# A change to a kernel

A Trainium2 kernel in Tile. Each change is traced through the code before it is run; then its result is given, and at the end why.

## The inputs

From the reference program:

~~~python
D_MODEL = 2048
BATCH = 1
SEQ = 256
DEPTH = 2
CONV_DIM = D_MODEL // 2
CONV_WIDTH = 31
NSA_HEADS = 16
NSA_HEAD_DIM = 64
NSA_KV_HEADS = 4
NSA_GROUP = NSA_HEADS // NSA_KV_HEADS
N_BRANCH = 3
CMP_LEN = 32
CMP_STRIDE = 16
CMP_HIDDEN = 2 * NSA_HEAD_DIM
SEL_LEN = 64
SEL_TOPK = 16
WINDOW = 512
Q_BLOCK = 128
FORCE_BONUS = 1e3
NEG_INF = -1e30
POOL_WINDOWS = (2, 4, 8, 16)
POOL_GROUPS = len(POOL_WINDOWS)
POOL_DIM = D_MODEL // POOL_GROUPS
D_FF = 4 * D_MODEL
EPS = 1e-6
Q_COLS = NSA_HEADS * NSA_HEAD_DIM
KV_COLS = NSA_KV_HEADS * NSA_HEAD_DIM
GATE_COLS = NSA_HEADS * N_BRANCH
IN_COLS = 2 * CONV_DIM + Q_COLS + 2 * N_BRANCH * KV_COLS + GATE_COLS
N_EVEN = (DEPTH + 1) // 2
N_ODD = DEPTH // 2
kernel_name = "hybrid_conv_nsa_pool_block"
_drawn_inputs = setup_inputs
def setup_inputs(seed: int = 0) -> dict:
    key = jax.random.key(seed)
    ks = jax.random.split(key, 24)
    nrm = lambda k, shape, s: jax.random.normal(k, shape, jnp.float32) * s
    dh = NSA_HEAD_DIM
    return {
        "x": nrm(ks[0], (BATCH, SEQ, D_MODEL), 1.0),
        "mix_norm": 1.0 + nrm(ks[1], (DEPTH, D_MODEL), 0.02),
        "mlp_norm": 1.0 + nrm(ks[2], (DEPTH, D_MODEL), 0.02),
        "w_mlp_in": nrm(ks[3], (DEPTH, D_MODEL, D_FF), D_MODEL ** -0.5),
        "w_mlp_out": nrm(ks[4], (DEPTH, D_FF, D_MODEL), D_FF ** -0.5),
        "w_in": nrm(ks[5], (N_EVEN, D_MODEL, IN_COLS), D_MODEL ** -0.5),
        "w_out": nrm(ks[6], (N_EVEN, D_MODEL, D_MODEL), D_MODEL ** -0.5),
        "conv_w": nrm(ks[7], (N_EVEN, CONV_WIDTH, CONV_DIM), CONV_WIDTH ** -0.5),
        "conv_b": nrm(ks[8], (N_EVEN, CONV_DIM), 0.01),
        "conv_ln_g": 1.0 + nrm(ks[9], (N_EVEN, CONV_DIM), 0.02),
        "conv_ln_b": nrm(ks[10], (N_EVEN, CONV_DIM), 0.01),
        "cmp_pos_k": nrm(ks[11], (N_EVEN, CMP_LEN, dh), 0.1),
        "cmp_pos_v": nrm(ks[12], (N_EVEN, CMP_LEN, dh), 0.1),
        "cmp_k_w1": nrm(ks[13], (N_EVEN, CMP_LEN * dh, CMP_HIDDEN), (CMP_LEN * dh) ** -0.5),
        "cmp_k_w2": nrm(ks[14], (N_EVEN, CMP_HIDDEN, dh), CMP_HIDDEN ** -0.5),
        "cmp_v_w1": nrm(ks[15], (N_EVEN, CMP_LEN * dh, CMP_HIDDEN), (CMP_LEN * dh) ** -0.5),
        "cmp_v_w2": nrm(ks[16], (N_EVEN, CMP_HIDDEN, dh), CMP_HIDDEN ** -0.5),
        "pool_w": nrm(ks[17], (N_ODD, POOL_GROUPS, POOL_DIM, POOL_DIM), POOL_DIM ** -0.5),
        "pool_scale": 1.0 + nrm(ks[18], (N_ODD, D_MODEL), 0.02),
        "final_norm": 1.0 + nrm(ks[19], (D_MODEL,), 0.02),
    }
def setup_inputs(seed=0):
    import zlib
    import numpy as np
    out = dict(_drawn_inputs(seed))
    spreads = {}
    factors = {'mix_norm': 3.814,
     'conv_b': 20.045,
     'conv_ln_g': 22.73,
     'conv_ln_b': 52.198,
     'cmp_pos_k': 8.0,
     'pool_scale': 17.466,
     'final_norm': 8.496,
     'mlp_norm': 7.187,
     'cmp_pos_v': 7.582}
    for name, (base, spread) in spreads.items():
        noise = np.random.default_rng([zlib.crc32(name.encode()), seed]).standard_normal(out[name].shape)
        drawn = base * np.exp(spread * noise) if base else spread * noise
        out[name] = __import__('jax').numpy.asarray(drawn.astype(out[name].dtype))
    for name, factor in factors.items():
        out[name] = (out[name] * factor).astype(out[name].dtype)
    return out
~~~

## The kernel

This version passes the check below. Parts that the changes do not touch are left out, as marked.

~~~python
from contextlib import ExitStack
import numpy as np
import concourse.bass as bass
import concourse.tile as tile
from concourse import mybir
from concourse._compat import with_exitstack
F32 = mybir.dt.float32
F32R = mybir.dt.float32r
AF = mybir.ActivationFunctionType
ALU = mybir.AluOpType
AX = mybir.AxisListType.X
PSUM = bass.MemoryType.PSUM
P = 128
S = 256
D = 2048
FF = 8192
KT = D // P
CONV = 1024
CW = 31
HEADS = 16
DH = 64
NCMP = 15
EPS = 1e-6
NEG = -1e30
AHEAD_DMA = 2
AHEAD_SPLIT = 2
RAW_BUFS = 3
PLAIN = 4
WARM = 2
RHO, SLACK = 0.9, 2.0
W_BUFS = 3
LAST_TAP = (1, 0)
DENSE = 8
O_ORDER = ((0, 0), (1, 0), (0, 1), (1, 1), (2, 0), (2, 1), (3, 0), (3, 1))
V_MIX0, V_MIX1, V_MLP0, V_MLP1, V_CB, V_LNG, V_LNB, V_PK, V_PV, V_PS, V_GF = 0, 16, 32, 48, 64, 72, 80, 88, 104, 120, 136
POOL_W = (2, 4, 8, 16)
class Meter:
    def __init__(self, engine):
        self.engine, self.t = engine, 0.0
    def __getattr__(self, name):
        fn = getattr(self.engine, name)
        def call(*args, **kw):
            n = max(int(np.prod(x.shape[1:])) for x in args if hasattr(x, "shape"))
            self.t += 0.06 + n / 960 + (0.06 if name == "scalar_tensor_tensor" else 0)
            return fn(*args, **kw)
        return call
class Weights:
    def __init__(self, nc, vector, pool, src, n):
        self.vector = vector
        self.nc, self.pool, self.src, self.n = nc, pool, src, n
        self.raw, self.parts = {}, {}
        self.loaded = self.split = self.used = 0
        self.done, self.cut, self.lead, self.work, self.hold = 0.0, 2, 0, self.pieces(), True
    def load(self, pieces=1):
        t = self.pool.tile([P, D], F32, tag="raw", bufs=RAW_BUFS, name="wraw")
        u, n = self.loaded, D // pieces
        self.raw[u] = t
        self.loaded += 1
        for i in range(pieces):
            self.nc.sync.dma_start(t[:, i * n:(i + 1) * n], self.src[u, :, i * n:(i + 1) * n])
            yield
    def load_to(self, k):
        while self.loaded <= min(k, self.n - 1):
            for _ in self.load():
                pass
    def pieces(self):
        nc = self.nc
        while self.split < self.n:
            if self.split >= PLAIN:
                raw = self.raw.pop(self.split)
                hi = self.pool.tile([P, D], F32R, tag="whi", bufs=W_BUFS, name="whi")
                lo = self.pool.tile([P, D], F32R, tag="wlo", bufs=W_BUFS, name="wlo")
                self.parts[self.split] = (hi, lo)
                cut = self.cut
                for h in range(cut):
                    c = slice(h * (D // cut), (h + 1) * (D // cut))
                    nc.scalar.activation(hi[:, c], raw[:, c], AF.Copy)
                    self.done = (h + 0.5) / cut
                    yield
                    self.vector.tensor_sub(lo[:, c], raw[:, c], hi[:, c].bitcast(F32))
                    self.done = (h + 1) / cut
                    if h < cut - 1:
                        yield
            self.split += 1
            self.done = 0.0
            yield
    def advance(self, k):
        while not self.hold and self.split < self.n and self.split + self.done < k:
            next(self.work)
    def quarter(self, q):
        self.advance(self.used + AHEAD_SPLIT - 1 + (q + 1) / 4)
    def next(self, k=4):
        u = self.used
        self.used += 1
        self.load_to(u + AHEAD_SPLIT + AHEAD_DMA)
        self.advance(u + AHEAD_SPLIT + self.lead)
        parts = (self.raw.pop(u),) if u < PLAIN else self.parts.pop(u)
        return [t.rearrange("p (k f) -> p k f", k=k) for t in parts]
@with_exitstack
def trunk(ctx: ExitStack, tc: tile.TileContext, a: dict, out: bass.AP, dump: dict | None = None):
    nc = tc.nc
    dump = dump or {}
    ctx.enter_context(tc.manual_schedule())
    const = ctx.enter_context(tc.tile_pool(name="const", bufs=1, side="left"))
    wpool = ctx.enter_context(tc.tile_pool(name="wpool", bufs=1, side="left"))
    act = ctx.enter_context(tc.tile_pool(name="act", bufs=1, side="left"))
    vector = Meter(nc.vector)
    pe = [0.0]
    def mm(out, w, x, **kw):
        n = int(np.prod(x.shape[1:]))
        pe[0] += max(4 * n / 2400, 0.214) if x.dtype == F32 else max(n / 2400 + 0.0025, 0.107)
        nc.tensor.matmul(out, w, x, **kw)
    W = Weights(nc, vector, wpool, a["ws"], a["ws"].shape[0])
    xraw = act.tile([P, KT, S], F32, tag="xr", bufs=1, name="xraw")
    vec = const.tile([P, a["vec"].shape[1]], F32, name="vec")
    nc.scalar.dma_start(vec, a["vec"])
    first = [W.load(4), W.load(4)]
    for j in range(4):
        nc.sync.dma_start(xraw[:, 4 * j:4 * j + 4], a["xT"][:, 4 * j:4 * j + 4])
        for f in first:
            next(f)
    for f in first:
        next(f, None)
    W.load_to(RAW_BUFS - 1)
    ident = const.tile([P, P], F32, name="ident")
    nc.scalar.dma_start(ident, a["ident"])
    identr = const.tile([P, P], F32R, name="identr")
    neg_half = const.tile([P, 2], F32, name="neg_half")
    vector.memset(neg_half, -0.5)
    nc.scalar.activation(const.tile([P, 2], F32, name="table"), neg_half, AF.Square)
    onesm = const.tile([P, P], F32, name="onesm")
    vector.memset(onesm, 1.0 / CONV)
    def rms(ss, scale=1.0 / D):
        ms = const.tile([P, 2], F32, tag="ms", bufs=2, name="ms")
        vector.tensor_scalar(ms, ss, scale, EPS, op0=ALU.mult, op1=ALU.add)
        r = const.tile([P, 2], F32, tag="r", bufs=2, name="r")
        nc.gpsimd.tensor_tensor(r, ms, neg_half, op=ALU.pow)
        return r
    def transpose(out, src):
        n = src.shape[0]
        pe[0] += 0.218
        nc.tensor.transpose(out, src, ident[0:n, 0:n])
    def split_evac(hi, lo, src):
        nc.scalar.activation(hi, src, AF.Copy)
        vector.tensor_sub(lo, src, hi.bitcast(F32))
    xT = [None] * 4
    x = None
    def split_x_tiles(dts, g0):
        for dt in dts:
            if dt % 4 == 0:
                xT[dt // 4] = act.tile([P, 4, 512], F32R, tag="xT", bufs=4, name="xT")
            nc.scalar.activation(xT[dt // 4][:, dt % 4, 0:256], x[:, dt], AF.Copy, scale=vec[:, g0 + dt:g0 + dt + 1])
        for dt in dts:
            t = xT[dt // 4][:, dt % 4]
            vector.scalar_tensor_tensor(t[:, 256:512], x[:, dt], vec[:, g0 + dt:g0 + dt + 1], t[:, 0:256].bitcast(F32),
                                        op0=ALU.mult, op1=ALU.subtract)
    with ExitStack() as mx:
        mix = mx.enter_context(tc.tile_pool(name="mix", bufs=1, side="right", reuse_waits="tile"))
        ps1 = mx.enter_context(ExitStack())
        ps = ps1.enter_context(tc.tile_pool(name="ps1", bufs=1, space=PSUM, reuse_waits="tile"))
        def acc1(n=256, dt=F32):
            return ps.tile([P, 512], dt, tag="acc", bufs=8, name="acc")[:, 0:n]
        zeros = mix.tile([P, 512], F32, tag="p", bufs=3, name="zeros")
        vector.memset(zeros, 0.0)
        for _ in range(WARM):
            mm(acc1(512), onesm, zeros, start=True, stop=True)
        def token_sum(src, out):
            for tok in range(2):
                mm(out[:, tok:tok + 1], src[:, tok * P:(tok + 1) * P], onesm[:, 0:1], start=(tok == 0), stop=True,
                   skip_group_check=True)
        def to_rows(src, t, out):
            for tok in range(2):
                transpose(t[:, tok * P:(tok + 1) * P], src[:, tok:tok + 1].to_broadcast([P, P]))
            nc.scalar.activation(out, t, AF.Copy)
        x32 = [mix.tile([P, 8, S], F32, tag="q8", bufs=2, name="x32") for _ in range(2)]
        sqt = mix.tile([P, 2, 4, S], F32, tag="e8", bufs=1, name="sq", padded_shape=[P, 2, 5, S])
        sq = [sqt[:, i] for i in range(2)]
        for j in range(4):
            xj = xraw[:, 4 * j:4 * j + 4]
            for dt in range(4 * j, 4 * j + 4):
                nc.scalar.activation(x32[j // 2][:, dt % 8], xraw[:, dt], AF.Copy,
                                     scale=vec[:, V_MIX0 + dt:V_MIX0 + dt + 1])
            vector.tensor_mul(sq[min(j, 1)], xj, xj)
            if j:
                vector.tensor_add(sq[0], sq[0], sq[1])
        for n in (2, 1):
            vector.tensor_add(sq[0][:, 0:n], sq[0][:, 0:n], sq[0][:, n:2 * n])
        nc.scalar.activation(identr, ident, AF.Copy)
        r0 = const.tile([P, 2], F32, name="r0")
        rbc = mix.tile([P, S], F32, name="rbc")
        pss = acc1(2)
        def start_steps():
            yield lambda: (token_sum(sq[0][:, 0], pss), vector.tensor_copy(r0, rms(pss, CONV / D)))
            yield lambda: (to_rows(r0, acc1(), rbc), split_x())
        def split_x():
            lo = []
            for j in range(4):
                xn = xraw[:, 4 * j:4 * j + 4]
                vector.tensor_tensor(xn, x32[j // 2][:, 4 * (j % 2):4 * (j % 2) + 4],
                                        rbc[:, None].to_broadcast([P, 4, 256]), op=ALU.mult)
                t = act.tile([P, 4, 512], F32R, tag="xT", bufs=4, name="xT")
                nc.scalar.activation(t[:, :, 0:256], xn, AF.Copy)
                lo.append(lambda t=t, xn=xn: vector.tensor_sub(t[:, :, 256:512], xn, t[:, :, 0:256].bitcast(F32)))
                if j:
                    lo.pop(0)()
                xT[j] = t
            lo.pop(0)()
            W.hold = False
        cw = const.tile([P, 8, CW], F32, name="cw")
        nc.scalar.dma_start(cw, a["cw"])
        conv = None
        steps = [lambda: None] * 2 + list(start_steps())
        def pump(all=False):
            nonlocal conv
            while conv is not None and (all or vector.t < RHO * pe[0] + SLACK):
                what = next(conv, "end")
                if what == "end":
                    conv = None
                elif what == "wait":
                    return
        def beside(q):
            W.quarter(q)
            pump()
            if steps:
                steps.pop(0)()
        ln_steps = []
        def unit_cols(*accs):
            ws = [W.next(16) for _ in accs]
            for u in range(4):
                X = xT[u]
                for acc, w in zip(accs, ws):
                    for k in range(4):
                        kk_ = 4 * u + k
                        st, sp = kk_ == 0, kk_ == 15
                        if len(w) == 1:
                            mm(acc, w[0][:, kk_], x32[kk_ // 8][:, kk_ % 8], start=st, stop=sp)
                        else:
                            hi, lo = w
                            mm(acc, hi[:, kk_], X[:, k, 0:256], start=st, stop=False)
                            mm(acc, hi[:, kk_], X[:, k, 256:512], start=False, stop=False)
                            mm(acc, lo[:, kk_], X[:, k, 0:256], start=False, stop=sp)
                beside(u)
        def mm3_toks(acc, X, k, hi, lo, tok, first, last):
            xh, xl = X[:, k, tok * P:(tok + 1) * P], X[:, k, 256 + tok * P:256 + (tok + 1) * P]
            mm(acc, xh, hi, start=first, stop=False)
            mm(acc, xh, lo, start=False, stop=False)
            mm(acc, xl, hi, start=False, stop=last)
        csum = mix.tile([P, S], F32, name="csum")
        def conv_ops():
            for c0 in range(0, 8, 2):
                while c0 + 1 >= conv_ready:
                    yield "wait"
                for j in range(CW):
                    for ct in (c0, c0 + 1):
                        o, w = cacc[:, ct], cw[:, ct, j:j + 1]
                        if j == 0:
                            vector.tensor_scalar(o, cin[:, ct, 0:256], w, vec[:, V_CB + ct:V_CB + ct + 1],
                                                    op0=ALU.mult, op1=ALU.add)
                        else:
                            vector.scalar_tensor_tensor(o, cin[:, ct, j:j + 256], w, o, op0=ALU.mult, op1=ALU.add)
                        yield
                if c0 == 0:
                    vector.tensor_add(csum, cacc[:, 0], cacc[:, 1])
                else:
                    for ct in (c0, c0 + 1):
                        vector.tensor_add(csum, csum, cacc[:, ct])
                        yield
        conv = conv_ops()
        def glu(g, late_g, a, late_a, out):
            sg = mix.tile([P, 256], F32, tag="row", bufs=4, name="sg")
            if late_g:
                vector.tensor_mul(sg, g, rbc)
            nc.scalar.activation(sg, sg if late_g else g, AF.Sigmoid)
            if late_a:
                vector.tensor_mul(sg, sg, rbc)
            vector.tensor_mul(out, a, sg)
        conv_ready = 0
        g0, a0 = acc1(), acc1()
        unit_cols(g0, a0)
        for ct in range(1, 8):
            g, a_ = acc1(), acc1()
            late = [W.used + i < PLAIN for i in range(2)]
            unit_cols(g)
            if ct == 1:
                ctile = act.tile([P, 8 * 286 + 8 * 256], F32, tag="xr", bufs=1, name="ctile")
                cin = ctile[:, 0:8 * 286].rearrange("p (c t) -> p c t", c=8)
                cacc = ctile[:, 8 * 286:].rearrange("p (c t) -> p c t", c=8)
                nc.gpsimd.memset(cin[:, :, 0:30], 0.0)
                glu(g0, True, a0, True, cin[:, 0, 30:286])
            unit_cols(a_)
            glu(g, late[0], a_, late[1], cin[:, ct, 30:286])
            conv_ready = ct + 1
        w1 = []
        for i in range(2):
            t = mix.tile([P, KT, P], F32, tag="q8", bufs=2, name="w1")
            nc.gpsimd.dma_start(t, a["cmp_w1"][i])
            w1.append(t)
        w2 = const.tile([P, 2, P], F32, name="w2")
        nc.gpsimd.dma_start(w2, a["cmp_w2"])
        wgl = []
        for i in range(2):
            t = mix.tile([P, 512], F32, tag="tt", bufs=3, name="wgl")[:, 0:384]
            nc.gpsimd.dma_start(t, a["wgl"][:, i * 384:(i + 1) * 384])
            wgl.append(t.rearrange("p (k f) -> p k f", k=8))
        kk = mix.tile([P, 2, 5, 256], F32, tag="e8", bufs=1, name="kk")
        nc.gpsimd.memset(kk[:, :, 4], 0.0)
        for pr, v0 in enumerate((V_PK, V_PV)):
            nc.scalar.activation(kk[:, pr, 4, 0:32:2], vec[:, v0:v0 + 16], AF.Copy)
        for pr in range(2):
            for i in range(2):
                acc = acc1()
                unit_cols(acc)
                for s in range(2):
                    src = acc[64 * s:64 * s + 64]
                    nc.scalar.activation(kk[0:64, pr, 2 * i + s], src, AF.Copy)
                    nc.scalar.activation(kk[64:128, pr, 2 * i + s, 0:255], src[:, 1:256], AF.Copy)
        kk2 = mix.tile([P, 2, 2, 2, 256], F32R, name="kk2")
        klo = mix.tile([P, 2, 2, 256], F32R, name="klo")
        v = mix.tile([P, 2, 2, 256], F32, name="v")
        def keys_values(br):
            for i in range(2):
                acc = acc1()
                unit_cols(acc)
                hi = mix.tile([P, 256], F32R, tag="row", bufs=4, name="khi")
                split_evac(hi, klo[:, i, br], acc)
                for h in range(2):
                    for o in range(2):
                        nc.scalar.activation(kk2[64 * o:64 * o + 64, i, h, br], hi[64 * h:64 * h + 64].bitcast(F32), AF.Copy)
            accs = [acc1() for _ in range(2)]
            for u in range(2):
                hi, lo = W.next(8)
                for tok in range(2):
                    for k in range(8):
                        mm3_toks(accs[tok], xT[2 * u + k // 4], k % 4, hi[:, k], lo[:, k], tok,
                                 u == 0 and k == 0, u == 1 and k == 7)
                        if k % 4 == 3:
                            beside(2 * tok + k // 4)
            for tok in range(2):
                nc.scalar.activation(v[:, br, tok], accs[tok], AF.Copy)
        hid = mix.tile([P, 2, 4, 16], F32, name="hid")
        wg = [None]
        def hidden_steps(i):
            pc = []
            def product(k0):
                if k0 == 0:
                    pc.append(acc1(75))
                for k in range(k0, k0 + 4):
                    mm(pc[0], w1[i][:, k], kk[:, i, :, 2 * k:2 * k + 225:16], start=(k == 0), stop=(k == KT - 1))
            def silu():
                pb = const.tile([P, 1], F32, tag="pb", bufs=2, name="pb")
                vector.tensor_copy(pb, pc[0][:, 60:61])
                hz = const.tile([P, 4, 15], F32, tag="hz", bufs=2, name="hz")
                vector.tensor_scalar(hz.rearrange("p g n -> p (g n)"), pc[0][:, 0:60], pb, None, op0=ALU.add)
                hs = const.tile([P, 4, 15], F32, tag="hs", bufs=2, name="hs")
                nc.scalar.activation(hs, hz, AF.Sigmoid)
                nc.gpsimd.memset(hid[:, i, :, 15:16], 0.0)
                vector.tensor_mul(hid[:, i, :, 0:15], hz, hs)
            return [lambda k0=k0: product(k0) for k0 in range(0, KT, 4)] + [silu]
        def split_gates():
            w = mix.tile([P, KT, P], F32R, tag="q8", bufs=2, name="wg")
            wg[0] = w
            for i in range(2):
                k = slice(8 * i, 8 * i + 8)
                nc.scalar.activation(w[:, k, 48:64], wgl[i][:, :, 0:16], AF.Copy, scale=0.0)
                split_evac(w[:, k, 0:48], w[:, k, 64:112], wgl[i])
        kcT = mix.tile([P, 2, 2, 2, 16], F32R, name="kcT")
        vb = mix.tile([P, 4, 4, 64], F32, name="vb")
        def cmp_keys():
            pc = acc1(64)
            mm(pc, w2[:, 0], hid[:, 0].rearrange("p g n -> p (g n)"), start=True, stop=True)
            kc = pc.rearrange("p (m h n) -> p m h n", m=2, h=2)
            nc.scalar.activation(kcT[:, :, :, 0], kc, AF.Copy)
            nc.scalar.activation(kcT[:, :, :, 1], kc, AF.Copy, scale=0.0)
            for half in range(2):
                b = slice(64 * half, 64 * half + 64)
                vector.tensor_sub(kcT[b, :, half, 1], kc[b, :, half], kcT[b, :, half, 0].bitcast(F32))
        hv = mix.tile([P, 4, 4, 32], F32, tag="p", bufs=3, name="hv")
        nc.gpsimd.memset(hv, 0.0)
        nc.gpsimd.memset(vb, 0.0)
        def cmp_vals():
            for r in range(4):
                nc.scalar.activation(hv[:, :, r, 0:16], hid[:, 1], AF.Copy)
        def cmp_vals2():
            pc = acc1()
            for g in range(4):
                mm(pc[:, g * 64:(g + 1) * 64], hv[:, g].rearrange("p r n -> p (r n)"), w2[:, 1, 0:64],
                   start=True, stop=True)
            for r in range(4):
                nc.scalar.activation(vb[32 * r:32 * r + 32, :, r], pc[32 * r:32 * r + 32].rearrange(
                    "p (g d) -> p g d", g=4), AF.Copy)
        nop = lambda: None
        steps += [nop, nop] + hidden_steps(0) + hidden_steps(1) + [split_gates, cmp_keys,
                                                                   cmp_vals, nop, nop, cmp_vals2]
        keys_values(0)
        keys_values(1)
        assert not steps
        gates = mix.tile([P, 2, HEADS, 3], F32, name="gates")
        pg = acc1()[0:112]
        for k in range(KT):
            X, w = xT[k // 4], wg[0][:, k]
            mm(pg, w[:, 0:112], X[:, k % 4, 0:256], start=(k == 0), stop=False, skip_group_check=True)
            mm(pg[0:64], w[:, 0:64], X[:, k % 4, 256:512], start=False, stop=(k == KT - 1), skip_group_check=True)
        gT = mix.tile([P, 256], F32, tag="row", bufs=4, name="gT")
        nc.scalar.activation(gT[0:112], pg, AF.Copy)
        pgt = [None]
        def gates_1():
            pgt = bank("T")[:, 0:224].rearrange("p (t c) -> p t c", t=2)
            for tok in range(2):
                transpose(pgt[:, tok], gT[0:112, tok * P:(tok + 1) * P])
            g = gates.rearrange("p t h b -> p t (h b)")
            nc.scalar.activation(g, pgt[:, :, 64:112], AF.Copy)
            vector.tensor_add(g, g, pgt[:, :, 0:48])
            nc.scalar.activation(g, g, AF.Sigmoid)
        masks = const.tile([P, P + 33], F32, name="masks")
        nc.gpsimd.dma_start(masks, a["masks"])
        cmaskr = const.tile([P, P], F32R, name="cmaskr")
        nc.scalar.activation(cmaskr, masks[:, 0:P], AF.Copy)
        valid = masks[:, P + 32:P + 33]
        madd = masks[:, P:P + 32].rearrange("p (t n) -> p t n", t=2)
        ps1.close()
        ps2 = mx.enter_context(ExitStack())
        ps = ps2.enter_context(tc.tile_pool(name="ps2", bufs=1, space=PSUM, reuse_waits="tile"))
        o_tok = mix.tile([P, 2, 1024], F32, tag="e8", bufs=1, name="o_tok")
        qT, Pt, Tt, SM, PV, PC, PP, ab = {}, {}, {}, {}, {}, {}, {}, {}
        def bank(tag, dt=F32):
            return ps.tile([P, 512], dt, tag=tag, bufs=2, name=tag)
        def of_step(s):
            return s // 4, s // 2 % 2, 1 - s % 2
        def scores(s):
            j, half, tok = of_step(s)
            n = P * (tok + 1)
            b = slice(64 * half, 64 * half + 64)
            S_ = bank("S")[:, 0:2 * n].rearrange("p (b k) -> p b k", b=2)
            q = qT[j][:, half, tok * P:(tok + 1) * P]
            mm(S_, q, kk2[:, j // 4, half, :, 0:n], start=True, stop=False)
            mm(S_, q[b], klo[b, j // 4, :, 0:n], start=False, stop=False)
            mm(S_[:, :, n - P:n], identr, cmaskr[:, None].to_broadcast([P, 2, P]), start=False, stop=True)
            if s % 4 == 0:
                SM[j] = const.tile([P, 2, 2, 2], F32, tag="sums", bufs=4, name="sums")
            nb = const.tile([P, 2], F32, tag="nb", bufs=3, name="nb")
            p = mix.tile([P, 2, n], F32, tag="p", bufs=3, name="p", padded_shape=[P, 2, 256])
            vector.tensor_reduce(nb, S_, axis=AX, op=ALU.max, negate=True)
            def exps():
                for br in range(2):
                    nc.scalar.activation(p[:, br], S_[:, br], AF.Exp, bias=nb[:, br:br + 1],
                                         accum_out=SM[j][:, tok, half, br:br + 1])
                return p
            Pt[s] = exps
        def transpose_p(s):
            n = 2 * (of_step(s)[2] + 1)
            p = Pt.pop(s).rearrange("p b (k q) -> p (b k) q", q=P)
            t = bank("T")
            for i in range(n):
                transpose(t[:, i * P:(i + 1) * P], p[:, i])
            def evac():
                tt = mix.tile([P, n, P], F32, tag="tt", bufs=3, name="tt", padded_shape=[P, 4, P])
                nc.scalar.activation(tt.rearrange("p b q -> p (b q)"), t[:, 0:n * P], AF.Copy)
                return tt
            Tt[s] = evac
        def transposed():
            for s in Tt:
                if callable(Tt[s]):
                    Tt[s] = Tt[s]()
        def values(s):
            j, half, tok = of_step(s)
            g = 2 * (j // 4) + half
            if s % 4 == 0:
                PV[j] = bank("PV").rearrange("p (t h b d) -> p t h b d", t=2, h=2, b=2)
            tt = Tt.pop(s)
            nk = tok + 1
            for br in range(2):
                for kb in range(nk):
                    mm(PV[j][:, tok, half, br], tt[:, br * nk + kb], v[:, br, kb, g * 64:(g + 1) * 64],
                       start=(s % 4 == 0 and br == 0 and kb == 0), stop=(kb == nk - 1), skip_group_check=True)
        def o_view(m, r):
            return o_tok[:, :, m * 512:(m + 1) * 512].rearrange("p t (h r d) -> p t h r d", h=2, r=4)[:, :, :, r]
        def combine(j):
            m, r = divmod(j, 4)
            w = const.tile([P, 2, 2, 2], F32, tag="w", bufs=2, name="w")
            vector.reciprocal(w, SM.pop(j))
            vector.tensor_mul(w, w, gates[:, :, 8 * m + r:8 * m + r + 5:4, 1:3])
            tmp = mix.tile([P, 2, 2, 2, 64], F32, tag="ln", bufs=3, name="cmb")
            vector.tensor_tensor(tmp.rearrange("p t h b d -> p (t h b) d"),
                                    PV.pop(j).rearrange("p t h b d -> p (t h b) d"),
                                    w.rearrange("p t h b -> p (t h b)")[:, :, None].to_broadcast([P, 8, 64]),
                                    op=ALU.mult)
            vector.tensor_add(o_view(m, r), tmp[:, :, :, 0], tmp[:, :, :, 1])
        def step(s):
            def run():
                transposed()
                if 0 <= s - 1 < 32:
                    Pt[s - 1] = Pt[s - 1]()
                if 0 <= s - 2 < 32:
                    transpose_p(s - 2)
                if s < 32:
                    scores(s)
                if 0 <= s - 4 < 32:
                    values(s - 4)
                if s >= 8 and s % 4 == 0:
                    combine((s - 8) // 4)
            return run
        def cmp_scores(j):
            m, r = divmod(j, 4)
            transposed()
            sc = (ab.pop(j)[:, 256:384] if j < 7 else bank("T")[:, 0:128]).rearrange("p (t h i n) -> p t h i n", t=2, h=2, i=2)
            for tok in range(2):
                for half in range(2):
                    mm(sc[:, tok, half], qT[j][:, half, tok * P:(tok + 1) * P], kcT[:, m, half],
                       start=(tok == 0 and half == 0), stop=True, skip_group_check=True)
            if r == 0:
                PC[m] = mix.tile([P, 2, 2, 4, 16], F32, tag="scm", bufs=1, name="scm")
            lo = const.tile([P, 2, 2, 16], F32, tag="sclo", bufs=2, name="sclo")
            nc.scalar.activation(lo, sc[:, :, :, 1], AF.Copy)
            pc = PC[m][:, :, :, r]
            vector.tensor_add(pc, sc[:, :, :, 0], lo)
            vector.tensor_add(pc, pc, madd[:, :, None].to_broadcast([P, 2, 2, 16]))
        def cmp_exp(m):
            PP[m] = mix.tile([P, 2, 2, 4, 32], F32, tag="pp", bufs=1, name="pp")
            nc.gpsimd.memset(PP[m], 0.0)
            cm = const.tile([P, 16], F32, tag="cm", bufs=2, name="cm")
            s3 = PC[m].rearrange("p t h r n -> p (t h r) n")
            vector.tensor_reduce(cm, s3, axis=AX, op=ALU.max)
            vector.tensor_tensor(s3, s3, cm[:, :, None].to_broadcast([P, 16, 16]), op=ALU.subtract)
            nc.scalar.activation(s3, s3, AF.Exp)
        def cmp_weigh(m):
            s3 = PC[m].rearrange("p t h r n -> p (t h r) n")
            sm = const.tile([P, 2, 2, 4], F32, tag="csm", bufs=2, name="csm")
            sm3 = sm.rearrange("p t h r -> p (t h r)")
            vector.tensor_reduce(sm3, s3, axis=AX, op=ALU.add)
            vector.reciprocal(sm3, sm3)
            for half in range(2):
                g = 2 * m + half
                vector.tensor_mul(sm[:, :, half], sm[:, :, half], gates[:, :, 4 * g:4 * g + 4, 0])
            vector.tensor_scalar(sm[:, 0], sm[:, 0], valid, None, op0=ALU.mult)
            pp = PP[m]
            vector.tensor_tensor(pp.rearrange("p t h r n -> p (t h r) n")[:, :, 0:16], s3,
                                    sm3[:, :, None].to_broadcast([P, 16, 16]), op=ALU.mult)
            PC[m] = pp
        def cmp_transpose(m):
            transposed()
            t = bank("T")
            for tok in range(2):
                for half in range(2):
                    i = 2 * tok + half
                    transpose(t[:, i * P:(i + 1) * P], PC[m][:, tok, half].rearrange("p r n -> p (r n)"))
            pcT = mix.tile([P, 2, 2, P], F32, tag="ln", bufs=3, name="pcT")
            nc.scalar.activation(pcT.rearrange("p t g q -> p (t g q)"), t, AF.Copy)
            PC[m] = pcT
        def cmp_values(m):
            transposed()
            for half in range(2):
                g = 2 * m + half
                pv = bank("T")
                for tok in range(2):
                    mm(pv[:, tok * 256:(tok + 1) * 256], PC[m][:, tok, half], vb[:, g].rearrange("p r d -> p (r d)"),
                       start=(tok == 0), stop=True, skip_group_check=True)
                o = o_tok[:, :, g * 256:(g + 1) * 256]
                vector.tensor_add(o, o, pv.rearrange("p (t d) -> p t d", t=2))
        yc = [None, None]
        ln = {}
        def ln_mean():
            transposed()
            pm = bank("T")[:, 0:256]
            mm(pm, onesm, csum, start=True, stop=True)
            ln["mean"] = mix.tile([P, 256], F32, tag="row", bufs=4, name="mean")
            nc.scalar.activation(ln["mean"], pm, AF.Copy)
        def pair(i):
            return cacc[:, 2 * i:2 * i + 2]
        def ln_center(i):
            vector.tensor_tensor(pair(i), pair(i), ln["mean"][:, None].to_broadcast([P, 2, 256]), op=ALU.subtract)
        def ln_square(i):
            ln[i] = mix.tile([P, 2, 256], F32, tag="ln", bufs=3, name="sq")
            nc.scalar.activation(ln[i], pair(i), AF.Square)
        def ln_add(i):
            sq = ln.pop(i)
            if i == 0:
                vector.tensor_add(csum, sq[:, 0], sq[:, 1])
            else:
                for k in range(2):
                    vector.tensor_add(csum, csum, sq[:, k])
        def ln_var():
            transposed()
            pv = bank("T")[:, 0:2]
            token_sum(csum, pv)
            ln["rstd"] = rms(pv, 1.0)
        def ln_rows():
            transposed()
            out = mix.tile([P, 256], F32, tag="row", bufs=4, name="rstd")
            to_rows(ln["rstd"], bank("T")[:, 0:256], out)
            ln["rstd"] = out
        def ln_scale(i):
            for ct in (2 * i, 2 * i + 1):
                vector.scalar_tensor_tensor(cacc[:, ct], cacc[:, ct], vec[:, V_LNG + ct:V_LNG + ct + 1],
                                               ln["rstd"], op0=ALU.mult, op1=ALU.mult)
        def bias(ct):
            return vec[:, V_LNB + ct:V_LNB + ct + 1]
        def ln_sigmoid(i):
            ln[i] = mix.tile([P, 2, 256], F32, tag="ln", bufs=3, name="lsg")
            for k in range(2):
                ct = 2 * i + k
                nc.scalar.activation(ln[i][:, k], cacc[:, ct], AF.Sigmoid, bias=bias(ct))
        def ln_swish(i):
            sg = ln.pop(i)
            for k in range(2):
                ct = 2 * i + k
                vector.scalar_tensor_tensor(cacc[:, ct], cacc[:, ct], bias(ct), sg[:, k], op0=ALU.add, op1=ALU.mult)
        def y_part(i, h):
            if i % 2 == 0 and yc[i // 2] is None:
                yc[i // 2] = mix.tile([P, 4, 512], F32R, tag="q8", bufs=2, name="yc")
            return yc[i // 2][:, 2 * (i % 2):2 * (i % 2) + 2, 256 * h:256 * h + 256]
        def ln_hi(i):
            nc.scalar.activation(y_part(i, 0), pair(i), AF.Copy)
        def ln_lo(i):
            vector.tensor_sub(y_part(i, 1), pair(i), y_part(i, 0).bitcast(F32))
        def pipelined(*stages):
            return [both(*[one(f, t - k) for k, f in enumerate(stages) if 0 <= t - k < 4])
                    for t in range(3 + len(stages))]
# ... lines 618 to 622 left out
        def o_transposed(m, b):
            if not yo:
                yo.extend(act.tile([P, 4, 512], F32R, tag="xT", bufs=4, name="yo") for _ in range(2))
            transposed()
            tp = bank("T")
            for d2 in range(2):
                dt = 4 * m + 2 * b + d2
                for tok in range(2):
                    transpose(tp[:, d2 * 256 + tok * P:d2 * 256 + (tok + 1) * P], o_tok[:, tok, dt * P:(dt + 1) * P])
            split_evac(yo[m][:, 2 * b:2 * b + 2, 0:256], yo[m][:, 2 * b:2 * b + 2, 256:512],
                       tp.rearrange("p (d t) -> p d t", d=2))
        W.cut = 4
        steps += [gates_1]
        for j in range(8):
# ... lines 637 to 639 left out
            qT[j] = mix.tile([P, 2, 256], F32R, tag="q", bufs=2, name="q")
# ... lines 641 to 669 left out
        def load_x(i, n, tag, bufs):
            t = (act if tag == "xT" else mix).tile([P, n, S], F32, tag=tag, bufs=bufs, name="xt",
                                                   padded_shape=[P, 8, S])
            nc.sync.dma_start(t, a["xT"][:, 4 * i:4 * i + n])
            for q in range(n // 4):
                xt[i + q] = t[:, 4 * q:4 * q + 4]
        load_x(0, 8, "xT", 4)
        load_x(2, 4, "xT", 4)
        def o_half():
            if ln_steps and conv is None:
                ln_steps.pop(0)()
            for _ in range(2 if len(steps) > DENSE else 1):
                if steps:
                    steps.pop(0)()
            pump()
        def out_unit(acc, Y, u, between, done):
            hi, lo = W.next()
            order = [(k, i) for k in range(4) for i in range(2)] if u == 0 else [(k, i) for i in range(2) for k in range(4)]
            for n, (k, i) in enumerate(order):
                X = Y[:, k]
                for ft in range(2):
                    o, f = acc[i][:, ft], slice((2 * i + ft) * P, (2 * i + ft + 1) * P)
                    mm(o, hi[:, k, f], X[:, 0:256], start=(u == 0 and k == 0 and ft == 0), stop=False,
                       skip_group_check=True)
                    mm(o, hi[:, k, f], X[:, 256:512], start=False, stop=False, skip_group_check=True)
                    mm(o, lo[:, k, f], X[:, 0:256], start=False, stop=(u == 1 and k == 3), skip_group_check=True)
                if u == 1 and k == 3:
                    done(i)
                if n % 2:
# ... lines 699 to 701 left out
        for dc, u in O_ORDER:
            if (dc, u) == (1, 0):
                while len(steps) > 4:
                    steps.pop(0)()
            if u == 0:
                accs[dc] = [bank("S" if dc % 2 else "acc").rearrange("p (f t) -> p f t", f=2) for _ in range(2)]
            if u == 1 and dc == 0:
                while steps:
                    steps.pop(0)()
                o_transposed(1, 0)
                o_transposed(1, 1)
                load_x(3, 4, "e8", 1)
            def add(i):
                d = xt[dc][:, 2 * i:2 * i + 2]
                vector.tensor_add(d, d, accs[dc][i])
            out_unit(accs[dc], yo[u], u, o_half, add)
            if (dc, u) == LAST_TAP:
                pump(all=True)
        while len(ln_steps) > 2:
            ln_steps.pop(0)()
        if "cacc" in dump:
# ... lines 723 to 726 left out
        ps = ctx.enter_context(tc.tile_pool(name="ps3", bufs=1, space=PSUM, reuse_waits="tile"))
        def bank3():
            return ps.tile([P, 512], F32, tag="acc", bufs=8, name="acc")
        x = act.tile([P, KT, S], F32, tag="xr", bufs=1, name="x")
        for dc, u in O_ORDER:
            if u == 0:
                accs[dc] = [bank3().rearrange("p (f t) -> p f t", f=2) for _ in range(2)]
            def finish(i):
                dt = 4 * dc + 2 * i
                vector.tensor_add(x[:, dt:dt + 2], xt[dc][:, 2 * i:2 * i + 2], accs[dc][i])
                split_x_tiles((dt, dt + 1), V_MLP0)
            out_unit(accs[dc], yc[u], u, lambda: ln_steps and ln_steps.pop(0)(), finish)
        if "x1" in dump:
            nc.sync.dma_start(dump["x1"], x)
    W.lead, W.cut = 1, 2
    mlp = ctx.enter_context(tc.tile_pool(name="mlp", bufs=1, side="right", reuse_waits="tile"))
    def add_squares(dt, ssq, add=True):
        if dt == 0:
            nc.scalar.activation(ssq, x[:, dt], AF.Square)
        else:
            j = mlp.tile([P, 256], F32, tag="sq", bufs=2, name="sq")
            nc.scalar.activation(j, x[:, dt], AF.Square)
            if add:
                vector.tensor_add(ssq, ssq, j)
            return j
    def ssq_tile():
        return mlp.tile([P, 256], F32, tag="ssq", bufs=2, name="ssq")
    def unit_wide(acc, X):
        hi, lo = W.next(16)
        for k in range(16):
            Xk = X[k // 4][:, k % 4]
            if k < 15:
                mm(acc, hi[:, k], Xk, start=(k == 0), stop=False)
            mm(acc[:, 0:256], lo[:, k], Xk[:, 0:256], start=False, stop=False)
        mm(acc, hi[:, 15], Xk, start=False, stop=True)
    def both_halves(acc):
        b = mlp.tile([P, 256], F32, tag="b", bufs=3, name="b")
        nc.scalar.activation(b, acc[:, 256:512], AF.Copy)
        t = mlp.tile([P, 256], F32, tag="t", bufs=3, name="t")
        vector.tensor_add(t, acc[:, 0:256], b)
        return t
    def hidden(acc, h):
        t = both_halves(acc)
        vector.scalar_tensor_tensor(t, t, 0.0, t, op0=ALU.max, op1=ALU.mult)
        split_evac(h[:, 0:256], h[:, 256:512], t)
    def h_tile():
        return mlp.tile([P, 4, 512], F32R, tag="h", bufs=5, name="h")
    def first_hidden(out):
        accs = [bank3() for _ in range(4)]
        for u in range(4):
            hi, lo = W.next()
            for ft in range(4):
                f = slice(ft * P, (ft + 1) * P)
                for k in range(4):
                    X = xT[u][:, k]
                    last = u == 3 and k == 3
                    if not last:
                        mm(accs[ft], hi[:, k, f], X, start=(u == 0 and k == 0), stop=False)
                    mm(accs[ft][:, 0:256], lo[:, k, f], X[:, 0:256], start=False, stop=False)
                    if last:
# ... lines 787 to 790 left out
    def run_mlp(after, first=None):
        ssq = ssq_tile()
        r2 = mlp.tile([P, 256], F32, tag="r2", bufs=2, name="r2")
        for c in range(4):
            hT = []
            for ft in range(16):
                if ft % 4 == 0:
                    hT.append(h_tile())
                if c == 0 and ft < 4:
                    if ft == 0:
                        for _ in first_hidden(hT[0]) if first is None else first(hT):
                            pass
                    continue
                acc = bank3()
                unit_wide(acc, xT)
                hidden(acc, hT[-1][:, ft % 4])
                if c == 0 and 4 <= ft < 12:
                    add_squares(2 * ft - 8, ssq)
                    add_squares(2 * ft - 7, ssq)
                if c == 0 and ft == 14:
                    pr = bank3()[:, 0:256]
                    mm(pr, onesm, ssq, start=True, stop=True)
                    vector.tensor_scalar(r2, pr, CONV / D, EPS, op0=ALU.mult, op1=ALU.add)
                    vector.reciprocal(r2, r2)
            for dt in range(16):
                acc = bank3()
                if c == 3 and dt == 15:
                    hi, lo = W.next(16)
                    acc = acc[:, 0:256]
                    for k in range(16):
                        X = hT[k // 4][:, k % 4]
# ... lines 822 to 824 left out
                    t = mlp.tile([P, 256], F32, tag="t", bufs=3, name="t")
# ... lines 826 to 833 left out
    def factor(parts):
        pss = bank3()[:, 0:2]
        for i, ssq in enumerate(parts):
            for tok in range(2):
                mm(pss[:, tok:tok + 1], ssq[:, tok * P:(tok + 1) * P], onesm[:, 0:1], start=(i == 0 and tok == 0),
                   stop=True, skip_group_check=True)
        return rms(pss, CONV / D)
    pm = mlp.tile([P, 2, 4, 256], F32R, name="pm")
    def load_pm(i):
        pmf = mlp.tile([P, 4, 256], F32, tag="z", bufs=4, name="pmf")
        nc.scalar.dma_start(pmf.rearrange("p g t -> p (g t)"), a["pm"][:, i * 1024:(i + 1) * 1024])
        return lambda: nc.scalar.activation(pm[:, i], pmf, AF.Copy)
    pm_parts = [load_pm(i) for i in range(2)]
    first_cols = mlp.tile([P, 4, 15], F32, name="first_cols")
    nc.scalar.dma_start(first_cols.rearrange("p g t -> p (g t)"), a["first_cols"].to_broadcast([P, 60]))
    psw = mlp.tile([P, KT], F32, name="psw")
# ... lines 850 to 853 left out
    def after0(dt):
        split_x_tiles((dt,), V_MIX1)
        add_squares(dt, ssq1)
        if pm_parts:
            pm_parts.pop()()
# ... lines 859 to 861 left out
    def pool_project(gi):
        hi, lo = W.next()
        acc = [bank3() for _ in range(2)]
        X = xT[gi]
        for k in range(4):
            for tok in range(2):
                xh, xl = (X[:, k, i * 256 + tok * P:i * 256 + (tok + 1) * P] for i in range(2))
                mm(acc[tok], xh, hi[:, k], start=(k == 0), stop=False)
                mm(acc[tok], xh, lo[:, k], start=False, stop=False)
                mm(acc[tok], xl, hi[:, k], start=False, stop=(k == 3))
        return acc
    def pool_split(acc):
        z = [mlp.tile([P, 2, 512], F32R, tag="z", bufs=4, name="z") for _ in range(2)]
        for tok in range(2):
            nc.scalar.activation(z[tok][:, 0], acc[tok], AF.Copy, scale=r1[:, tok:tok + 1])
        for tok in range(2):
            vector.scalar_tensor_tensor(z[tok][:, 1], acc[tok], r1[:, tok:tok + 1], z[tok][:, 0].bitcast(F32),
                                        op0=ALU.mult, op1=ALU.subtract)
        return z
    def pool_mean(gi, z):
        acc = [bank3().rearrange("p (f t) -> p f t", f=2) for _ in range(2)]
        for ft in range(4):
            o, f = acc[ft // 2][:, ft % 2], slice(ft * P, (ft + 1) * P)
            for i in range(2):
                mm(o, z[0][:, i, f], pm[:, 0, gi], start=(ft % 2 == 0 and i == 0), stop=False, skip_group_check=True)
                mm(o[:, P:256], z[1][:, i, f], pm[:, 1, gi, P:256], start=False, stop=(i == 1), skip_group_check=True)
        for i in range(2):
# ... lines 889 to 895 left out
    def pool_and_first(hT):
        pool_mean(1, z1)
        units = first_hidden(hT[0])
        z2 = pool_split(proj2)
        next(units)
        pool_mean(2, z2)
        z3 = pool_split(proj3)
        next(units)
        pool_mean(3, z3)
        yield from units
# ... lines 906 to 914 left out
    def last(dt):
        sq = add_squares(dt, ssq2, dt < 15)
        if dt == 15:
            sums.append(factor([ssq2, sq]))
        nc.scalar.activation(x[:, dt], x[:, dt], AF.Copy, scale=vec[:, V_GF + dt:V_GF + dt + 1])
# ... lines 920 to 923 left out
    rs = mlp.tile([P, 256], F32, tag="t", bufs=3, name="rs")
# ... lines 925 to 931 left out
def _units(w, k, f):
    K, F = w.shape
    u = w.reshape(K // (k * P), k, P, F // f, f).transpose(3, 0, 2, 1, 4)
    return u.reshape(-1, P, k * f)
# ... lines 936 to 949 left out
    def mlp(l):
        for c in range(4):
            fs = slice(c * 2048, (c + 1) * 2048)
            w1 = n["w_mlp_in"][l][:, fs]
            if c == 0:
                yield _units(w1[:, :512], 4, 512)
                w1 = w1[:, 512:]
            yield _units(w1, 16, P)
            yield _units(n["w_mlp_out"][l][fs], 16, P)
# ... lines 959 to 988 left out
def kernel(**inputs):
    import concourse.bacc as bacc
    from concourse.bass_utils import run_bass_kernel_spmd
    arrays = _layout(inputs)
    nc = bacc.Bacc("TRN2", target_bir_lowering=False, num_devices=1)
    aps = {k: nc.dram_tensor(f"in_{k}", v.shape, mybir.dt.from_np(v.dtype), kind="ExternalInput").ap()
           for k, v in arrays.items()}
    out = nc.dram_tensor("out", (P, KT, S), F32, kind="ExternalOutput").ap()
    with tile.TileContext(nc) as tc:
        trunk(tc, aps, out)
    r = run_bass_kernel_spmd(nc, [{f"in_{k}": v for k, v in arrays.items()}], core_ids=[0])
    return r.results[0]["out"].transpose(2, 1, 0).reshape(1, S, D)
~~~

## The check

Each version is built for the chip and then run in the instruction-level simulator with its race detector on. The run must end, and the outputs must be finite and agree with the reference within bounds. A version can fail by a data race, a semaphore race, a deadlock, NaN or inf, wrong values, a read of memory that it has not written, or a refusal by the build. The simulator fills memory that was never written with NaN and refuses most reads of bytes that still belong to an earlier tile. Tile gives a tile its slot at its first write; tiles of one tag take their slots in the order in which the code first writes them, while other ready work may be reordered; a deadlock over slots is found when the kernel is built. The race detector takes semaphore waits and drains, with what follows from them, as order. Queue order serves between TensorE's matmuls and transposes, except in the row-tile case below; on another engine it does not order a compute instruction's write after an earlier compute instruction's read, whatever the distance. It also counts as data races, when nothing orders them, two engines on one PSUM bank and 32-partition quadrant, reads included; two matmuls from different row tiles of one tiling mode into one bank and quadrant; and two Pool instructions in which different Q7 cores both read or both write the same 16 partitions, the cores being counted from each operand's start partition. A wait on an engine's compute instruction covers its earlier compute instructions. Most reads of SBUF or PSUM bytes last written under another tensor's name are refused, padding included.

## Change 1, to the kernel above

~~~diff
--- before.py
+++ after.py
@@ -212,7 +212,9 @@
         steps = [lambda: None] * 2 + list(start_steps())
         def pump(all=False):
             nonlocal conv
-            while conv is not None and (all or vector.t < RHO * pe[0] + SLACK):
+            vector.t = max(vector.t, RHO * pe[0] + SLACK - 2)
+        print('PUMP',vector.t,pe[0],W.used)
+        while conv is not None and (all or vector.t < RHO * pe[0] + SLACK):
                 what = next(conv, "end")
                 if what == "end":
                     conv = None
~~~

### Trace

1. The single hunk edits `pump`.
   - It adds `vector.t = max(vector.t, RHO * pe[0] + SLACK - 2)` at 12 spaces, inside `pump`.
   - It adds `print(...)` at 8 spaces.
   - It moves the `while conv is not None ...` header from 12 spaces to 8. The loop body stays at 16 spaces.
   - No tile, bank, tag, shape or semaphore is named. The state touched is the Python generator `conv` and the meter `vector.t`.

2. Does the file still parse? Eight spaces is the body level of `with ExitStack() as mx:` in `trunk`, so `print` and `while` are statements of `trunk`. The loop body at 16 spaces is one consistent deeper block. The `return` sits inside `trunk`, a plain function without `yield`, so it is legal. `nonlocal conv` still finds `conv` bound in `trunk`. `all` at that level is the builtin, which is truthy, and `trunk` assigns no such name. `W.used` and `pe[0]` exist, and `vector.t` is an attribute of `Meter`. The build gets past this point.

3. What does the moved loop do? It runs once, where `pump` is defined. A few lines above stands `conv = None`, so `conv is not None` is False and there are zero trips. The `return` is not reached. The generator comes later, with `conv = conv_ops()`, and the loop is never met again.

4. What does `pump` do now? `beside(q)` calls `W.quarter(q)`, then `pump()`, then one entry of `steps`. On the first call `pump` raises `vector.t` to at least `0.9 * pe[0] + 0` and returns. A middle call in `keys_values` does the same. The last call is `pump(all=True)` at `(dc, u) == LAST_TAP`, and its argument is now unused. Each call issues no instruction.

5. Is `next(conv, ...)` called anywhere else? In the printed lines it appears only in the moved loop. The body of `conv_ops` therefore never starts. The lines that vanish are:
   - `vector.tensor_scalar(o, cin[:, ct, 0:256], ...)`, the first write of each `cacc[:, ct]`;
   - the 30 further taps for each of 8 channel tiles, 248 vector instructions in all with the first taps;
   - `vector.tensor_add(csum, cacc[:, 0], cacc[:, 1])`, the first write of `csum`, and the six adds after it.

6. Do the other paths continue meanwhile? `steps` is still popped in `beside`, one entry a call, so `assert not steps` counts as before. `W.quarter` does not depend on `conv`. `glu` still writes `cin[:, ct, 30:286]`, and `nc.gpsimd.memset(cin[:, :, 0:30], 0.0)` is still issued. `ctile` thus gets its slot with only its first 8 * 286 columns written; the `cacc` columns stay unwritten. The attention steps read `qT`, `kk2` and `v`, not `cacc`. Nothing fails there.

7. Is the layer norm perhaps skipped as well, so that nobody reads `csum`? In `o_half`, `if ln_steps and conv is None:` is False for ever, because `conv` still holds the unfinished generator. After the `O_ORDER` loop, however, `while len(ln_steps) > 2: ln_steps.pop(0)()` has no test of `conv`. The filling of `ln_steps` lies in omitted lines; `ln_mean`, `ln_center` and the rest are its evident contents, since the second `out_unit` loop uses `yc[u]`, which only `y_part` creates.

8. Who wrote the bytes that these steps read? `ln_mean` issues `mm(pm, onesm, csum, start=True, stop=True)`. `csum` is `mix.tile([P, S], F32, name="csum")`. Its other writer, `ln_add`, runs on the squares, and those follow centring, which needs the mean. So the matmul reads a tile without any earlier write, one that has not even received a slot. If that were let through, `ln_center` would read the unwritten `cacc` columns of `ctile` next.

9. Could the fault show under another name? If `ln_steps` were empty, `yc[0]` would stay `None` and `Y[:, k]` would raise a Python error; that rests on unseen lines and is unlikely. If the reads were let through, NaN fill would travel through `pm` and the norm into `x`. Removing vector work adds no new accesses, and Tile adds the waits for those that remain, so no race arises from the hunk.

10. Forecast: the indentation takes the loop out of `pump`, so the convolution is never issued. The fault met first is the read of the never-written `csum` in `ln_mean`, on every schedule, followed by reads of never-written `cacc`. NaN in the output ranks behind it, because the unwritten read comes before any value built on it.

Verdict before the run: it reads memory that it has not written, or goes out of bounds (chance of passing: 2 in 100).

### Result

The version read memory that it had not written, or went out of bounds.

~~~text
RuntimeError: Attempt to read data for sbuf tensor csum_140 (id: 23) accessed memory that's uninitialized
~~~

## Trying a fix

Steps 3, 5 and 8 already found this: csum_140 in the message is the `csum` tile that `ln_mean` reads. The repair has to make `pump` drive `conv` again, so the print and the loop header go to 12 spaces, and the new floor on `vector.t` stays.

~~~diff
--- before.py
+++ after.py
@@ -214,6 +214,6 @@
             nonlocal conv
             vector.t = max(vector.t, RHO * pe[0] + SLACK - 2)
-        print('PUMP',vector.t,pe[0],W.used)
-        while conv is not None and (all or vector.t < RHO * pe[0] + SLACK):
+            print('PUMP',vector.t,pe[0],W.used)
+            while conv is not None and (all or vector.t < RHO * pe[0] + SLACK):
                 what = next(conv, "end")
                 if what == "end":
~~~

The taps and `csum` adds are issued again, and `pump(all=True)` at `LAST_TAP` issues any remainder before the norm, since `conv_ready` is then 8. The floor limits each ordinary call to about 2 of metered work, so taps come later. New risk: a shifted order of norm steps against attention tiles of tags `ln`, `row` and `T`. Each keeps its lifetime within its slots, so this weighs little. The print only adds output while building. Chance of passing: 92 in 100.

The patched version passed the check.

The run confirms that the indentation was the fault and that the floor on `vector.t` can stay; the patched version was not run on a chip. The patch cures the fault and adds no order. The `print` now runs at each call of `pump`; it could have gone after the function at 8 spaces. "Each keeps its lifetime within its slots" partly guesses at left-out lines; the pass showed no fault there.

## Why change 1 failed

The rule that decides is the check's own: memory is written before it is read. Before the change, the loop inside `pump` issued the convolution, and `pump(all=True)` issued what remained of it before `o_half` ran the norm steps.

A chip would be harmed too: the code issues no convolution, so the norm would work on leftover bytes. That was not run.

The trace in hindsight. The forecast was right. Steps 3 and 5 decided it. The counts hold: 31 taps times 8 channel tiles is 248, and three later pairs give six adds.

Step 4 is false in "The last call is `pump(all=True)`": `LAST_TAP` is `(1, 0)`, second of the eight entries of `O_ORDER`, and the six later `out_unit` calls of that loop are still handed `o_half`, which ends in `pump()`.

Step 8 is false in "has not even received a slot" if meant of the built program: the simulator ran a read of `csum` as an sbuf tensor.

Step 7 rested on omitted lines for the filling of `ln_steps`. The message settles that `csum` is read, so step 9's empty-list doubt falls. The reads of never-written `cacc` named second do not arise in the patched version, where the loop runs and writes `cacc` first.

To carry over. When an edit changes the indentation around a loop that drives a generator, find which function the loop now belongs to, what the generator variable holds when the loop runs, and whether anything else advances it. Then list the first writes inside the generator and look for consumers that run without waiting for it to finish.
